# A change to a kernel

A Trainium2 kernel in raw Bass. Each change is traced through the code before it is run; then its result is given, and at the end why.

## The inputs

From the reference program:

~~~python
D_MODEL = 1024
BATCH = 1
SEQ = 256
DEPTH = 1
PLE_DIM = 256
D_POOL = 512
POOL_WINDOWS = (2, 4, 8, 16)
N_POOL_GROUPS = len(POOL_WINDOWS)
POOL_GROUP = D_POOL // N_POOL_GROUPS
D_ATTN = D_MODEL - D_POOL
N_HEADS = 8
HEAD_DIM = D_ATTN // N_HEADS
MOBA_BLOCK = 256
MOBA_TOPK = 3
Q_CHUNK = 32
NUM_BUCKETS = 32
MAX_DISTANCE = 128
D_FF = 2816
CONV_WIDTH = 3
EPS = 1e-6
D_IN = D_POOL + 3 * D_ATTN
DEPTH_2 = 2
N_MEM = 256
N_MIXERS = 3
HEAD_DIM_2 = 64
MIX_HEADS = 12
MIX_WIDTH = MIX_HEADS * HEAD_DIM_2
XA_HEADS = 4
XA_WIDTH = XA_HEADS * HEAD_DIM_2
OUT_IN = MIX_WIDTH + XA_WIDTH
ROPE_THETA = 500000.0
ROT_DIM = HEAD_DIM_2 // 4
LN_EPS = 1e-5
RMS_EPS = 1e-6
DEEPNORM_ALPHA = (2.0 * DEPTH_2) ** 0.25
DEEPNORM_BETA = (8.0 * DEPTH_2) ** -0.25
NSA_KV_HEADS = 4
NSA_GROUP = MIX_HEADS // NSA_KV_HEADS
NSA_KV_WIDTH = NSA_KV_HEADS * HEAD_DIM_2
CMP_LEN = 32
CMP_STRIDE = 16
CMP_HIDDEN = 128
SEL_BLOCK = 64
SEL_TOPK = 16
WINDOW = 512
NSA_QBLOCK = 32
MLA_Q_RANK = 256
def setup_inputs(seed=0):
    out = dict(first_inputs(seed))
    for name, value in second_inputs(seed + 1).items():
        if name != "x":
            out[name + "_2"] = value
    return out
def setup_inputs(seed=0):
    import zlib
    import numpy as np
    out = dict(_drawn_inputs(seed))
    spreads = {}
    factors = {'conv_b': 3.584,
     'nsa_cmp_pe_2': 6.227,
     'mla_q_norm_2': 8.0,
     'mla_kv_norm_2': 8.0,
     'moe_b_grp_2': 6.314,
     'moe_b_exp_2': 8.0}
    for name, (base, spread) in spreads.items():
        noise = np.random.default_rng([zlib.crc32(name.encode()), seed]).standard_normal(out[name].shape)
        drawn = base * np.exp(spread * noise) if base else spread * noise
        out[name] = __import__('jax').numpy.asarray(drawn.astype(out[name].dtype))
    for name, factor in factors.items():
        out[name] = (out[name] * factor).astype(out[name].dtype)
    return out
~~~

## The kernel

This version passes the check below. Parts that the changes do not touch are left out, as marked.

~~~python
from contextlib import ExitStack
import numpy as np
import concourse.bass as bass
from concourse import mybir
F32 = mybir.dt.float32
F32R = mybir.dt.float32r
I32 = mybir.dt.int32
ALU = mybir.AluOpType
ACT = mybir.ActivationFunctionType
AX = mybir.AxisListType
T, D = 256, 1024
KC = 8
BIG = 1.0e30
DFF = 2816
NJ = DFF // 128
ALPHA = 4.0 ** 0.25
CAP = 64
NCMP = 15
TWO_PI_INV = float(np.float32(1.0 / (2.0 * np.pi)))
MAGIC = float(1.5 * 2.0 ** 23)
def two_pi_parts():
    parts, rest = [], 2.0 * np.pi
    for _ in range(4):
        m, e = np.frexp(rest)
        p = np.ldexp(np.floor(m * 512.0) / 512.0, e)
        parts.append(float(p))
        rest -= p
    return parts
# ... lines 29 to 39 left out
    onehot = np.zeros((33, 384), np.float32)
    ok = dist >= 0
    onehot[bucket[ok], j[ok]] = -1.0
# ... lines 43 to 54 left out
    row = np.concatenate([inv, cnt.reshape(-1), rank])
    row = np.broadcast_to(row, (128, row.size))
# ... lines 57 to 61 left out
C_ID, C_MASK, C_COK, C_INV, C_CNT, C_RANK, C_FLIP, C_UP, C_ONE, C_IOTA = 0, 128, 384, 414, 438, 502, 506, 634, 762, 890
C_TWO = C_IOTA + CAP
C_ALL = C_TWO + CAP
class Queue:
    def __init__(self, sem, serial=False):
        self.sem, self.count, self.ops, self.seen = sem, 0, [], {}
        self.serial = serial
    def wait(self, *toks):
        for tok in toks:
            if tok is None:
                continue
            if isinstance(tok, list):
                self.wait(*tok)
                continue
            sem, n = tok
            if self.seen.get(sem.name, 0) < n:
                self.seen[sem.name] = n
                self.ops.append(("wait", sem, n))
    def do(self, fn, *toks, inc=True):
        self.wait(*toks)
        if self.serial and self.count:
            self.wait((self.sem, self.count))
        if not inc:
            self.ops.append(("op", fn, None, 0))
            return None
        self.count += 1
        self.ops.append(("op", fn, self.sem, 1))
        return (self.sem, self.count)
    def dma(self, fn, sem, *toks):
        self.wait(*toks)
        self.ops.append(("op", fn, sem, 16))
# ... lines 93 to 111 left out
    def __init__(self, ap):
        self.ap, self.free = ap, []
        Place.made.append(self)
class Slot:
    def __init__(self, ap, sems):
        self.ap, self.halves = ap, [Place(ap[:, 0:2048]), Place(ap[:, 2048:4096])]
        for h, s in zip(self.halves, sems):
            h.sem, h.n = s, 0
    def give(self, toks):
        for h in self.halves:
            h.free = list(toks)
    free = property(None, give)
class Ring:
    def __init__(self, places):
        self.places, self.at = places, 0
    def take(self):
        p = self.places[self.at % len(self.places)]
        self.at += 1
        return p
def build(nc, ins, out, const, onehot, scratch):
    ctx = ExitStack()
    Place.made.clear()
    with ctx:
        def sb(name, shape, dt=F32):
            return ctx.enter_context(nc.sbuf_tensor(name, shape, dt))
        def sem(name):
            return ctx.enter_context(nc.semaphore(name))
        PE, V, S, G, SP = (Queue(sem(n)) for n in ("s_pe", "s_dve", "s_act", "s_pool", "s_sp"))
        G.serial = V.serial = S.serial = True
        banks = [Place(ctx.enter_context(nc.psum_tensor(f"ps{i}", [128, 512], F32))) for i in range(8)]
        work = Ring(banks[0:4])
        acc = banks[4:8]
        NSLOT = 5
        slots = []
        for i in range(NSLOT):
            if i == NSLOT - 2:
                with ExitStack() as same:
                    cuts = Ring([Place([same.enter_context(nc.sbuf_tensor(f"{n}{j}", [128, 1024], F32R))
# ... lines 150 to 152 left out
        ahead = []
        def fetch(units):
            got = [stream(*u, halves=h) for u, h in units]
            ahead.extend(got)
        def fork(count, tok, short, long):
# ... lines 158 to 194 left out
            return join
        def stream(*parts, halves=False):
            if ahead:
                return ahead.pop(0)
            sl = (mring if halves else wring).take()
            toks = []
            for h, (dst, src) in zip(sl.halves, parts):
                SP.dma(lambda e, d=dst(sl.ap), s=src: e.dma_start(d, s), h.sem,
                       h.free if halves else [o.free for o in sl.halves])
                h.n += 16
                toks.append((h.sem, h.n))
            sl.free = []
            return sl, toks
        def cols(w, kc, n0, n):
            return (lambda a: a[:, 0:kc * n].rearrange("p (c n) -> p c n", c=kc),
                    w[:, n0:n0 + n].rearrange("(c p) n -> p c n", p=128))
        def wview(sl, kc, n):
            return sl.ap[:, 0:kc * n].rearrange("p (c n) -> p c n", c=kc)
        x = sb("x", [128, 2, D])
        with ExitStack() as same:
            hTr, yTr = (same.enter_context(nc.sbuf_tensor(n, [128, KC, T], F32R)) for n in ("hTr", "yTr"))
# ... lines 216 to 219 left out
        colv = sb("colv", [128, 112])
# ... lines 221 to 223 left out
        with ExitStack() as same:
            xgr = [same.enter_context(nc.sbuf_tensor(f"xgr{i}", [128, 2048], F32R)) for i in range(2)]
            whr = [same.enter_context(nc.sbuf_tensor(f"whr{i}", [128, 2, 512], F32R)) for i in range(4)]
            wlr = [same.enter_context(nc.sbuf_tensor(f"wlr{i}", [128, 2, 512], F32R)) for i in range(4)]
        with ExitStack() as same:
            h2h, h2l = (same.enter_context(nc.sbuf_tensor(n, [128, NJ, T], F32R)) for n in ("h2h", "h2l"))
# ... lines 230 to 235 left out
        mv = sb("mv", [128, 2, 2, T])
        wge = sb("wge", [128, 2, KC, 20])
        bge = sb("bge", [128, 2, 20])
        w2c = sb("w2c", [128, 2, 64])
# ... lines 240 to 243 left out
        def sm(n):
            a = small[:, sm_at[0]:sm_at[0] + n]
            sm_at[0] += n
            return a
        ar_at = [0]
        def ar(n):
            a = arena[:, ar_at[0]:ar_at[0] + n]
            ar_at[0] += n
            assert ar_at[0] <= 12360
            return a
        G_MIX, G_FFN, PSC, QN, KN, CW, CB = 0, 8, 16, 20, 22, 23, 89
        s_x, s_cst, s_mem, s_small = sem("s_x"), sem("s_cst"), sem("s_mem"), sem("s_small")
        s_early, s_bias, s_out = sem("s_early"), sem("s_bias"), sem("s_out")
        ar_at[0] = 0
        mem = ar(2 * D).rearrange("p (t d) -> p t d", t=2)
        memT = ar(KC * T).rearrange("p (c t) -> p c t", c=KC)
        qk1 = ar(8 * T).rearrange("p (g t) -> p g t", g=8)
        rows = ar(128)
        relx = ar(8)
        oh = ar(384)
        rb = ar(384)
        pes = ar(128)
        btab = ar(8 * 256).rearrange("p (h s) -> p h s", h=8)
        posi = sm(3).bitcast(I32)
        SP.dma(lambda e: e.dma_start(cst[:, :], const), s_cst)
        SP.dma(lambda e: e.dma_start(mem, ins["mem_2"][0].rearrange("(t p) d -> p t d", p=128)), s_mem)
        SP.dma(lambda e: e.dma_start(x[:, :, :], ins["x"][0].rearrange("(t p) d -> p t d", p=128)), s_x)
        early = 0
        at = 0
        for name, view in (("g_mix_pre", 8), ("g_ffn_pre", 8), ("pool_scale", 4), ("mla_q_norm_2", 2),
                           ("mla_kv_norm_2", 1), ("conv_w", 66), ("conv_b", 22)):
            src = ins[name]
            if name == "conv_w":
                src = src[0].rearrange("k (j p) -> (k j) p", p=128)
            else:
                src = src[0].rearrange("(j p) -> j p", p=128)
            S.dma(lambda e, a=at, v=view, s=src: e.dma_start(rows[a:a + v, :], s), s_early)
            at += view
            early += 16
        NROWS = at
        S.dma(lambda e: e.dma_start(relx[0:32, :], ins["rel_bias"]), s_early)
        S.dma(lambda e: e.dma_start(oh[0:33, :], onehot), s_early)
        for k in range(2):
            S.dma(lambda e, k=k: e.dma_start(pes[16 * k:16 * k + 16, :],
                                             ins["nsa_cmp_pe_2"][0, k].rearrange("(c q) d -> c (q d)", q=2)), s_early)
        early += 16 * 4
        pcol = ins["positions_2"].rearrange("a t -> t a")
        for t in range(2):
            S.dma(lambda e, t=t: e.dma_start(posi[:, t:t + 1], pcol[t * 128:t * 128 + 128, :]), s_early)
        S.dma(lambda e: e.dma_start(posi[0:NCMP, 2:3], pcol[31:256:16, :], allow_slow_non_contiguous=True), s_early)
        early += 16 * 3
        T_early = (s_early, early)
        T_cst, T_x, T_mem = (s_cst, 16), (s_x, 16), (s_mem, 16)
        ns = 0
        for i in range(2):
            S.dma(lambda e, i=i: e.dma_start(wge[:, i, :, 0:4],
                                             ins["moe_w_grp_2"][i].rearrange("(c p) n -> p c n", p=128)), s_small)
            S.dma(lambda e, i=i: e.dma_start(wge[:, i, :, 4:20],
                                             ins["moe_w_exp_2"][i].rearrange("(c p) n -> p c n", p=128)), s_small)
            S.dma(lambda e, i=i: e.dma_start(bge[:, i, 0:4], ins["moe_b_grp_2"][i].partition_broadcast(128)), s_small)
            S.dma(lambda e, i=i: e.dma_start(bge[:, i, 4:20], ins["moe_b_exp_2"][i].partition_broadcast(128)), s_small)
            S.dma(lambda e, i=i: e.dma_start(w2c[:, i, :], ins["nsa_cmp_w2_2"][0, i]), s_small)
            ns += 80
        wpool = ar(4 * 128).rearrange("p (g d) -> p g d", g=4)
        S.dma(lambda e: e.dma_start(wpool, ins["w_pool"][0].rearrange("g c d -> c g d")), s_small)
        ns += 16
        T_small = (s_small, ns)
        def gain(i, row):
            g = gains[i]
            G.dma(lambda e, a=g.ap, r=row: e.dma_start(a[:, :], r.partition_broadcast(128)), g.sem, g.free)
            g.n += 16
            g.free = []
            return g, (g.sem, g.n)
        gp, g0 = gain(0, ins["g_mix_pre"][0]), gain(1, ins["g_mix_post"][0])
        half_pow = sm(8)
        k_pow = G.do(lambda e: e.memset(half_pow, -0.5))
        def rsqrt(dst, src, eps, scale, tok):
            a = V.do(lambda e: e.tensor_scalar(dst, src, scale, eps, ALU.mult, ALU.add), tok)
            n = src.shape[-1]
            return G.do(lambda e: e.tensor_tensor(dst, dst, half_pow[:, 0:n], ALU.pow), a, k_pow)
        sq = sm(8)
        rstd = sm(4)
        mean = sm(4)
        flip = [0]
        def evac(dst, src, tok, scale=None, eng=None):
            if eng is None:
                flip[0] ^= 1
                eng = "S" if flip[0] else "V"
            if eng == "S":
                if scale is None:
                    return S.do(lambda e: e.copy(dst, src), tok)
                return S.do(lambda e: e.mul(dst, src, scale), tok)
            if scale is None:
                return V.do(lambda e: e.tensor_copy(dst, src), tok)
            return V.do(lambda e: e.tensor_scalar(dst, src, scale, None, ALU.mult), tok)
        def evac2(dst, src, tok, scale=None):
            hi, lo = dst
            if scale is None:
                a = S.do(lambda e: e.copy(hi, src), tok)
                return V.do(lambda e: e.tensor_tensor(lo, src, hi.bitcast(F32), ALU.subtract), a)
            a = S.do(lambda e: e.mul(hi, src, scale), tok)
            return V.do(lambda e: e.scalar_tensor_tensor(lo, src, scale, hi.bitcast(F32), ALU.mult, ALU.subtract), a)
        plan, cutq = [], []
        def split():
            if not plan:
                return
            u = plan[0]
            if u["at"] == 0:
                u["sl"], u["wt"] = stream(*u["parts"])
            j, m, sl, pc = u["at"], u["m"], u["sl"], cuts.take()
            hi, lo = (a[:, 0:m] for a in pc.ap)
            src = sl.ap[:, j * m:j * m + m]
            a = S.do(lambda e: e.copy(hi, src), u["wt"], pc.free)
            k = V.do(lambda e: e.tensor_tensor(lo, src, hi.bitcast(F32), ALU.subtract), a, u["wt"])
            u["at"] += 1
# ... lines 359 to 362 left out
        def start(units):
            plan.extend(dict(parts=p, m=m, n=n, at=0) for p, m, n in units)
            for _ in range(4):
                split()
        def by_cols(w, n0, n):
            return [cols(w, KC, n0, n)], 2 * n, KC // 2
        def three(out, l, r, first, last, group=False, inc=False):
            for i, (a, b) in enumerate(((0, 0), (0, 1), (1, 0))):
                d = PE.do(lambda e, a=a, b=b, i=i: e.matmul(out, l[a], r[b], start=first and i == 0, stop=last and i == 2,
                                                            skip_group_check=group), inc=inc and i == 2)
            return d
        def tok3(pair, ltok, n, use):
# ... lines 375 to 389 left out
            return d
        def feat3(pair, ltok, n, chunk, use):
            bks = [work.take() for _ in range(2)]
            PE.wait(ltok, *[b.free for b in bks])
            for j in range(KC // 2):
                pc, k = cutq.pop(0)
                PE.wait(k)
                ds = []
                for c in range(2):
                    for h in range(2):
                        for q in range(2):
                            o = q * n + chunk(c, h)
                            d = three(bks[c].ap[:, h * 256:h * 256 + 256], [a[:, o:o + 128] for a in pc.ap],
                                      [a[:, 2 * j + q, :] for a in pair], j == 0 and q == 0 and h == 0,
                                      j == 3 and q == 1 and h == 1, True, inc=h == 1 and q == 1)
                    ds.append(d)
                pc.free = [d]
                split()
            for c in range(2):
                bks[c].free = [use(c, bks[c].ap, ds[c])]
            return d
        def pairs(c, h):
            return (2 * c + h) * 128
        def turn_row(t, src, dst, tok, eng=None):
            res = []
            for c in range(2):
                bk = work.take()
                PE.wait(tok, bk.free, T_cst)
                for q in range(4):
                    d = PE.do(lambda e, b=bk.ap, q=q, kc=4 * c + q: e.transpose(
# ... lines 420 to 428 left out
            return res
        def turn(src, dst, toks):
            return turn_row(0, src, dst, toks[0]) + turn_row(1, src, dst, toks[1])
        def rms_row(t, src, tok, g, gtok):
            a = S.do(lambda e: e.activation(z[:, t, :], src[:, t, :], ACT.Square, accum_out=sq[:, t:t + 1]), tok)
            r = rsqrt(rstd[:, t:t + 1], sq[:, t:t + 1], 1e-6, 1.0 / D, a)
            k = V.do(lambda e: e.scalar_tensor_tensor(
                z[:, t, :], src[:, t, :], rstd[:, t:t + 1], g.ap[:, :], ALU.mult, ALU.mult), r, gtok)
            g.free = [k]
            return k
        def lin_tok(lT, ltok, kcs, w, n0, n, use):
            sl, wt = stream(cols(w, kcs, n0, n))
            wv = wview(sl, kcs, n)
            for t in range(2):
                bk = work.take()
                PE.wait(ltok, bk.free, wt)
                for k in range(kcs):
                    d = PE.do(lambda e, b=bk.ap, k=k, t=t: e.matmul(
                        b[:, 0:n], lT[:, k, t * 128:t * 128 + 128], wv[:, k, :],
                        start=(k == 0), stop=(k == kcs - 1)), inc=(k == kcs - 1))
                bk.free = [use(t, bk.ap, d)]
            sl.free = [d]
            return d
        def lin_feat(lT, ltok, kcs, w, n0, n, use):
            sl, wt = stream(cols(w, kcs, n0, n))
            wv = wview(sl, kcs, n)
            for c in range(n // 256):
                bk = work.take()
                PE.wait(ltok, bk.free, wt)
                for q in range(2):
                    for k in range(kcs):
                        d = PE.do(lambda e, b=bk.ap, k=k, q=q, c=c: e.matmul(
                            b[:, q * 256:q * 256 + 256], wv[:, k, (2 * c + q) * 128:(2 * c + q) * 128 + 128],
                            lT[:, k, :], start=(k == 0), stop=(k == kcs - 1)), inc=(q == 1 and k == kcs - 1))
                bk.free = [use(c, bk.ap, d)]
            sl.free = [d]
            return d
        def refill():
            while plan and len(cutq) < 4:
                split()
        def out_proj(pair, ltok, use, row):
            tok3(pair, ltok, 512, lambda t, b, tok: use(t, 0, b, tok))
            bks = [work.take() for _ in range(2)]
# ... lines 472 to 484 left out
        def rms_add_row(t, g, gtok, tok):
            a = V.do(lambda e: e.tensor_reduce(sq[:, 4 + t:5 + t], ss4[:, t, :], AX.X, ALU.add), tok)
            r = rsqrt(rstd[:, 2 + t:3 + t], sq[:, 4 + t:5 + t], 1e-6, 1.0 / D, a)
            k = V.do(lambda e: e.scalar_tensor_tensor(
                z[:, t, :], z[:, t, :], rstd[:, 2 + t:3 + t], g.ap[:, :], ALU.mult, ALU.mult), r, gtok)
            g.free = [k]
            return V.do(lambda e: e.tensor_tensor(x[:, t, :], x[:, t, :], z[:, t, :], ALU.add), k)
        ss4 = sm(4).rearrange("p (t h) -> p t h", t=2)
        def keep_sq(t, hf, b, tok):
            a = V.do(lambda e: e.tensor_copy(z[:, t, hf * 512:hf * 512 + 512], b[:, :]), tok)
            jk = Lb.take()
            k = S.do(lambda e: e.activation(jk.ap[:, :], z[:, t, hf * 512:hf * 512 + 512], ACT.Square,
                                            accum_out=ss4[:, t, hf:hf + 1]), a, jk.free)
            jk.free = [k]
            return k
        st = sm(24).rearrange("p (t h s) -> p t h s", t=2, h=2)
        mvv = sm(4).rearrange("p (t s) -> p t s", t=2)
        def add_stats(t, hf, b, tok):
            a = V.do(lambda e: e.scalar_tensor_tensor(
                z[:, t, hf * 512:hf * 512 + 512], x[:, t, hf * 512:hf * 512 + 512], ALPHA, b[:, :],
                ALU.mult, ALU.add), tok)
            V.do(lambda e: e.bn_stats(st[:, t, hf, :], z[:, t, hf * 512:hf * 512 + 512]), a)
            return a
        ln = {}
        def ln_load(i, jn):
            ln[i, jn] = gain(0, ins["ln_g_2"][i, jn]), gain(1, ins["ln_b_2"][i, jn])
        def ln_row(t, i, jn):
            (gg, gt), (gb, bt) = ln[i, jn]
            a = V.do(lambda e: e.bn_aggr(mvv[:, t, :], st[:, t, :, :].rearrange("p h s -> p (h s)")))
            r = rsqrt(rstd[:, t:t + 1], mvv[:, t, 1:2], 1e-5, 1.0, a)
            k = V.do(lambda e: e.tensor_scalar(z[:, t, :], z[:, t, :], mvv[:, t, 0:1], rstd[:, t:t + 1],
                                               ALU.subtract, ALU.mult), r)
            k = V.do(lambda e: e.tensor_tensor(z[:, t, :], z[:, t, :], gg.ap[:, :], ALU.mult), k, gt)
            q = V if t else G
            k2 = q.do(lambda e: e.tensor_tensor(x[:, t, :], z[:, t, :], gb.ap[:, :], ALU.add), k, bt)
            gg.free, gb.free = [k], [*gb.free, k2]
            return k2
        sbank, tbank, obank = Ring(banks[0:3]), Ring(banks[3:6]), Ring(banks[6:8])
        mrs = Ring([Place(sm(6)) for _ in range(4)])
        def attention(jobs, ready, pair_out):
            n = len(jobs)
            for i in range(n + 3):
# ... lines 527 to 582 left out
                if i >= 3:
# ... lines 584 to 588 left out
                    hp, t = j["half"] * 64, j["t"]
                    mm = [(j["v"][q][s], j["T"].ap[:, o * 128:o * 128 + 128]) for o, (q, s) in enumerate(j["todo"])]
                    mm += j.get("extra", [])
                    for o, (l, r) in enumerate(mm):
                        d = PE.do(lambda e, o=o, l=l, r=r, b=ob.ap, hp=hp, t=t, n=len(mm): e.matmul(
                            b[hp:hp + 64, t * 128:t * 128 + 128], l, r, start=(o == 0), stop=(o == n - 1)),
# ... lines 595 to 598 left out
        def pair_jobs(heads, make):
            jobs = []
            for h in range(heads):
                for t in range(2):
                    j = make(h, t)
                    j.update(t=t, half=h % 2, pair=h // 2, first=(h % 2 == 0 and t == 0), last=(h % 2 == 1 and t == 1))
                    jobs.append(j)
            return jobs
        def msk(t):
            return (mask[:, 128:256], 128) if t == 0 else (mask[:, 0:256], 256)
        T_memT = turn(mem, memT, [T_mem, T_mem])
        T_mk = []
        def mem_kv(i):
            w = ins["mem_w_kv_2"][i]
            def keep_k(c, b, tok, i=i):
                k = evac(mkT[:, i, :, :], b[:, :].rearrange("p (c t) -> p c t", c=2), tok)
                T_mk.append(k)
                return k
            def keep_v(t, b, tok, i=i):
                k = evac(mv[:, i, t, :], b[:, 0:256], tok)
                T_mk.append(k)
                return k
            lin_feat(memT, T_memT, KC, w, 0, 256, keep_k)
            T_mem_done = lin_tok(memT, T_memT, KC, w, 256, 256, keep_v)
        mem_kv(0)
        bk = work.take()
        PE.wait(T_early, T_cst)
        d1 = PE.do(lambda e, b=bk.ap: e.transpose(b[:, 0:NROWS], rows[0:NROWS, :], ident[0:NROWS, 0:NROWS]))
        T_col = V.do(lambda e, b=bk.ap: e.tensor_copy(colv[:, 0:NROWS], b[:, 0:NROWS]), d1)
        bk.free = [T_col]
        ang = sm(72).rearrange("p (k n) -> p k n", k=3)
        trig = sm(144).rearrange("p (q k n) -> p q k n", q=2, k=3)
        kk_ = sm(72).rearrange("p (k n) -> p k n", k=3)
        posf = sm(3)
        inv = cst[:, C_INV:C_INV + 24]
        a0 = V.do(lambda e: e.memset(posf, 0.0))
        V.do(lambda e: e.tensor_copy(posf[:, 0:2], posi[:, 0:2]), T_early, a0)
        a0 = V.do(lambda e: e.tensor_copy(posf[0:NCMP, 2:3], posi[0:NCMP, 2:3]))
        for k in range(3):
            a1 = V.do(lambda e, k=k: e.tensor_scalar(ang[:, k, :], inv, posf[:, k:k + 1], None, ALU.mult), a0, T_cst)
        for q, shift in ((0, 0.25), (1, 0.0)):
            b1 = V.do(lambda e, s=shift: e.tensor_scalar(kk_, ang, TWO_PI_INV, s, ALU.mult, ALU.add), a1)
            b1 = V.do(lambda e: e.tensor_scalar(kk_, kk_, MAGIC, None, ALU.add), b1)
            b1 = V.do(lambda e: e.tensor_scalar(kk_, kk_, MAGIC, None, ALU.subtract), b1)
            cur = ang
            for part in two_pi_parts():
                b1 = V.do(lambda e, q=q, c=cur, p=part: e.scalar_tensor_tensor(
                    trig[:, q, :, :], kk_, -p, c, ALU.mult, ALU.add), b1)
                cur = trig[:, q, :, :]
            if q == 0:
                b1 = V.do(lambda e: e.tensor_scalar(trig[:, 0, :, :], trig[:, 0, :, :], float(np.pi / 2), None,
                                                    ALU.add), b1)
            b1 = V.do(lambda e, q=q: e.tensor_scalar(trig[:, q, :, :], trig[:, q, :, :], 3.14159, -3.14159,
                                                     ALU.min, ALU.max), b1)
        T_trig = S.do(lambda e: e.activation(trig, trig, ACT.Sin), b1)
        def rope(x1, x2, k, lo, hi, heads, tmp, tok, p=128):
# ... lines 655 to 657 left out
                c, s = c.unsqueeze(1), s.unsqueeze(1)
            c, s = c.broadcast_to([p, *heads, n]), s.broadcast_to([p, *heads, n])
            V.wait(tok, T_trig)
            V.do(lambda e: e.tensor_tensor(tmp[0], x1, c, ALU.mult))
            V.do(lambda e: e.tensor_tensor(tmp[1], x2, s, ALU.mult))
            V.do(lambda e: e.tensor_tensor(tmp[2], x1, s, ALU.mult))
            a = V.do(lambda e: e.tensor_tensor(tmp[3], x2, c, ALU.mult))
            V.do(lambda e: e.tensor_tensor(x1, tmp[0], tmp[1], ALU.subtract), a)
            return V.do(lambda e: e.tensor_tensor(x2, tmp[2], tmp[3], ALU.add))
        a = G.do(lambda e: e.memset(relx[32:33, :], 1.0))
        bk = work.take()
        d = PE.do(lambda e, b=bk.ap: e.matmul(b[0:8, 0:384], relx[0:33, :], oh[0:33, :], start=True, stop=True),
                  T_early, a, bk.free)
        k = V.do(lambda e, b=bk.ap: e.tensor_copy(rb[0:8, :], b[0:8, 0:384]), d)
        bk.free = [k]
        S.dma(lambda e: e.dma_start(scratch, rb[0:8, :]), s_bias, k)
        for h in range(8):
            src = bass.AP(scratch.tensor, scratch.offset + h * 384, [[1, 128], [1, 256]])
            S.dma(lambda e, h=h, src=src: e.dma_start(qk1[:, h, :], src), s_bias, (s_bias, 16))
        T_hT = turn(z, (hTr, yTr), [rms_row(t, x, T_x, *gp) for t in range(2)])
        gf = gain(0, ins["g_ffn_pre"][0])
        w_in, w_up, w_down, w_n = ins["w_in"][0], ins["w_up"][0], ins["w_down"][0], ins["nsa_w_in_2"][0]
        start([by_cols(w_in, n0, 512) for n0 in (0, 512, 1024, 1536)]
              + [by_cols(ins["w_out"][0], n0, 512) for n0 in (0, 512)]
              + [([(lambda a, gv=gv: a[:, 0:4096].rearrange("p (c n) -> p c n", c=8)[:, :, gv * 256:gv * 256 + 256],
                    w_up[:, gv * DFF + u * 256:gv * DFF + u * 256 + 256].rearrange("(c p) n -> p c n", p=128))
                   for gv in range(2)], 1024, 4) for u in range(NJ // 2)]
              + [([(lambda a, n=n: a[:, 0:n * 1024].rearrange("p (c n) -> p c n", c=n),
                    w_down[u * 512:u * 512 + n * 128, :].rearrange("(c p) n -> p c n", p=128))], 1024, n)
                 for u, n in ((u, min(4, NJ - 4 * u)) for u in range(6))]
              + [by_cols(ins["w_ple_gate"][0], n0, 512) for n0 in (0, 512)]
              + [by_cols(w_n, c * 512, 512 if c < 5 else 36) for c in range(6)]
              + [by_cols(ins["w_out_2"][0], n0, 512) for n0 in (0, 512)])
        mem_kv(1)
        T_bias = []
        for c in range(4):
            bk = work.take()
            d = PE.do(lambda e, b=bk.ap, c=c: e.matmul(
                b[:, :], cst[:, C_FLIP:C_FLIP + 128], qk1[:, 2 * c:2 * c + 2, :], start=True, stop=True),
                (s_bias, 16 * 9), T_cst, bk.free)
            k = V.do(lambda e, b=bk.ap, c=c: e.tensor_copy(
                btab[:, 2 * c:2 * c + 2, :], b[:, :].rearrange("p (h s) -> p h s", h=2)), d)
# ... lines 700 to 702 left out
        bk = work.take()
        d = PE.do(lambda e, b=bk.ap: e.transpose(b[:, 0:32], pes[0:32, :], ident[0:32, 0:32]), bk.free)
        T_peT = V.do(lambda e, b=bk.ap: e.tensor_copy(peT, b[:, 0:32]), d)
        bk.free = [T_peT]
        cbias = sm(30).rearrange("p (t n) -> p t n", t=2)
        T_cb = V.do(lambda e: e.tensor_scalar(cbias, cok, -1.0, BIG, ALU.add, ALU.mult))
        uT = ar(4 * T).rearrange("p (g t) -> p g t", g=4)
        pA = ar(T)
        pB = ar(T)
        qT, kT = qk1[:, 0:4, :], qk1[:, 4:8, :]
        vt = ar(2 * 512).rearrange("p (t d) -> p t d", t=2)
        toks = {"u": [], "q": [], "k": [], "v": []}
        def keep(dst, key, scale=None):
            def use(c, b, tok):
                k = evac(dst[:, 2 * c:2 * c + 2, :], b[:, :].rearrange("p (c t) -> p c t", c=2),
                         [tok, T_bias], scale)
                toks[key].append(k)
                return k
            return use
# ... lines 722 to 724 left out
        def keep_vt(t, b, tok):
            k = evac(vt[:, t, :], b[:, :], tok)
            toks["v"].append(k)
            return k
        tok3((hTr, yTr), T_hT, 512, keep_vt)
        T_y = []
        def moba(h, t):
            w = 128 * (t + 1)
            r, c = 64 * (h % 2), h // 2
            bt = btab[:, h, 128:256] if t == 0 else btab[:, h, :]
            return dict(S=[(qT[r:r + 64, c, t * 128:t * 128 + 128], kT[r:r + 64, c, 0:w], w, bt, None)],
                        v=[[vt[:, s, h * 64:h * 64 + 64] for s in range(2)]])
        def moba_out(p, b, tok):
            k = evac2([yTr[:, 4 + p, :], hTr[:, 4 + p, :]], b[:, 0:256], tok)
            T_y.append(k)
            return k
        T_pool = []
        for g in range(4):
            src, tok = uT[:, g, :], toks["u"]
            for s in range(g + 1):
                sh = 1 << s
                dst = (pA, pB)[s % 2]
                G.do(lambda e, d=dst, c=src, sh=sh: e.tensor_copy(d[:, 0:sh], c[:, 0:sh]), tok)
                G.do(lambda e, d=dst, c=src, sh=sh: e.tensor_tensor(d[:, sh:T], c[:, sh:T], c[:, 0:T - sh], ALU.add))
                src = dst
            cn = cst[:, C_CNT + g * 16:C_CNT + g * 16 + 16]
            G.do(lambda e, c=src, cn=cn: e.tensor_tensor(c[:, 0:16], c[:, 0:16], cn, ALU.mult))
            G.do(lambda e, c=src, g=g: e.tensor_scalar(c[:, 16:T], c[:, 16:T], 0.5 ** (g + 1), None, ALU.mult))
            T_pool.append(G.do(lambda e, c=src, g=g: e.tensor_tensor(uT[:, g, :], c, uT[:, g, :], ALU.subtract)))
        V.wait(T_bias)
        attention(pair_jobs(8, moba), toks["q"] + toks["k"] + toks["v"], moba_out)
        for g in range(4):
            bk = work.take()
            d = PE.do(lambda e, b=bk.ap, g=g: e.matmul(b[:, 0:256], wpool[:, g, :], uT[:, g, :], start=True, stop=True),
                      T_pool[g], T_small, bk.free)
            k = evac2([yTr[:, g, :], hTr[:, g, :]], bk.ap[:, 0:256], [d, T_col], colv[:, PSC + g:PSC + g + 1])
            bk.free = [k]
            T_y.append(k)
        yk, T_h2 = [], []
        def keep_y(t, hf, b, tok):
            k = keep_sq(t, hf, b, tok)
            yk.append(k)
            return k
        def row_y(t):
            T_h2.append(rms_row(t, x, rms_add_row(t, *g0, yk), *gf))
        out_proj((yTr, hTr), T_y, keep_y, row_y)
        T_h2 = turn(z, (hTr, yTr), T_h2)
        refill()
        g1 = gain(1, ins["g_ffn_post"][0])
        ar_at[0] = 0
        ar_at[0] = 2 * NJ * T
        pT = ar(2 * T).rearrange("p (c t) -> p c t", c=2)
        ar_at[0] = 0
        sgm = ar(2 * D).rearrange("p (t d) -> p t d", t=2)
        zf = z[:, :, :].rearrange("p t d -> p (t d)")
        cbs = Ring([Place(zf[:, i * T:i * T + T]) for i in range(3)])
        gbs = Ring([Place(zf[:, (3 + i) * T:(3 + i) * T + T]) for i in range(3)])
        pin = zf[:, 6 * T:8 * T].rearrange("p (t d) -> p t d", t=2)
        s_p = sem("s_p")
        SP.dma(lambda e: e.dma_start(pin, ins["p"][0, 0].rearrange("(t p) d -> p t d", p=128)), s_p, T_h2)
        T_f = []
        for u in range(NJ // 2):
            def conv(q, b, d, u=u):
                j = 2 * u + q
                cb, gb = cbs.take(), gbs.take()
                w = [colv[:, CW + i * NJ + j:CW + i * NJ + j + 1] for i in range(3)]
                bias = colv[:, CB + j:CB + j + 1]
                c, g = cb.ap, gb.ap
                a = S.do(lambda e: e.activation(c, b[:, 0:256], ACT.Identity, bias=bias, scale=w[2]), d, cb.free, yk)
                a = V.do(lambda e: e.scalar_tensor_tensor(
                    c[:, 1:T], b[:, 0:T - 1], w[1], c[:, 1:T], ALU.mult, ALU.add), a)
                a = V.do(lambda e: e.scalar_tensor_tensor(
                    c[:, 2:T], b[:, 0:T - 2], w[0], c[:, 2:T], ALU.mult, ALU.add), a)
                a = S.do(lambda e: e.activation(g, c, ACT.Gelu_apprx_tanh), a, gb.free)
                cb.free = [a]
                free = V.do(lambda e: e.tensor_tensor(g, g, b[:, 256:512], ALU.mult), a)
                a = S.do(lambda e: e.copy(h2h[:, j, :], g), free)
                a = G.do(lambda e: e.tensor_tensor(h2l[:, j, :], g, h2h[:, j, :].bitcast(F32), ALU.subtract), a)
                gb.free = [a]
                T_f.append(a)
                return free
            feat3((hTr, yTr), T_h2, 512, lambda c, h: h * 256 + c * 128, conv)
        bk = work.take()
        PE.wait((s_p, 16), bk.free)
        for q in range(4):
            d = PE.do(lambda e, b=bk.ap, q=q: e.transpose(
                b[:, q * 128:q * 128 + 128], pin[:, q % 2, (q // 2) * 128:(q // 2) * 128 + 128], ident), inc=(q == 3))
        T_pT = evac(pT, bk.ap[:, :].rearrange("p (c t) -> p c t", c=2), d)
        bk.free = [T_pT]
        PE.wait(*[b.free for b in acc])
        def down_rows(j, pc, k, outs):
            PE.wait(k, T_f[j])
            for o in outs:
                t, hf = o // 2, o % 2
                d = three(acc[o].ap[:, :], [a[:, j, t * 128:t * 128 + 128] for a in (h2h, h2l)],
                          [a[:, hf * 512:hf * 512 + 512] for a in pc.ap], j == 0, j == NJ - 1, inc=o == outs[-1])
            return d
        for j in range(NJ - 4):
            pc, k = cutq.pop(0)
            pc.free = [down_rows(j, pc, k, range(4))]
# ... lines 825 to 827 left out
        for t in range(2):
            for q, (pc, k) in enumerate(pcs):
                d = down_rows(NJ - 4 + q, pc, k, (2 * t, 2 * t + 1))
            for hf in range(2):
                fk.append(keep_sq(t, hf, acc[2 * t + hf].ap, d))
# ... lines 833 to 836 left out
        ln_load(0, 0)
        T_x2T = turn(x, (hTr, yTr), T_x2)
        refill()
        def keep_sg(t, hf, b, tok):
            k = S.do(lambda e: e.activation(sgm[:, t, hf * 512:hf * 512 + 512], b[:, :], ACT.Sigmoid), tok)
            return k
        out_proj((hTr, yTr), T_x2T, keep_sg, lambda t: None)
        refill()
        T_sg = (S.sem, S.count)
# ... lines 846 to 863 left out
        sl.free = [d]
        def cross(i, xqT, tok):
            def make(h, t):
                r, c = 64 * (h % 2), h // 2
                return dict(S=[(xqT[r:r + 64, c, t * 128:t * 128 + 128], mkT[r:r + 64, i, c, :], 256, None, None)],
                            v=[[mv[:, i, s, h * 64:h * 64 + 64] for s in range(2)]])
            def fin(p, b, tok2):
                k = evac2([yTr[:, 6 + p, :], hTr[:, 6 + p, :]], b[:, 0:256], tok2)
                T_y.append(k)
                return k
            attention(pair_jobs(4, make), [*tok, *T_mk], fin)
        def turn_cols(src, c0, chunks, dst, tok, scale=None, step=128):
            res = []
            for c in range(0, chunks, 2):
# ... lines 878 to 902 left out
        def bc(a, n=4):
            return a.unsqueeze(2).broadcast_to([128, 2, n])
        def first_max(dst, src, mx, tok):
            a = V.do(lambda e: e.tensor_reduce(mx, src, AX.X, ALU.max), tok)
            a = V.do(lambda e: e.tensor_tensor(c4, src, bc(mx), ALU.is_equal), a)
            a = V.do(lambda e: e.tensor_tensor(c4, c4, rank, ALU.mult), a)
            a = V.do(lambda e: e.tensor_reduce(r2[4], c4, AX.X, ALU.max), a)
            return V.do(lambda e: e.tensor_tensor(dst, c4, bc(r2[4]), ALU.is_equal), a)
        most = sm(1)[0:1, :]
        most_i = sm(1).bitcast(I32)[0:1, :]
        pos = sm(32)
        def moe(i, tok, after):
            lgT = Lb.take()
            for t in range(2):
# ... lines 917 to 978 left out
            def unit(kind, ex):
                w = ins[{"g": "moe_w_gate_2", "u": "moe_w_up_2", "d": "moe_w_down_2"}[kind]][i, ex]
                n = w.shape[1]
                return [(lambda a, h=h: a[:, h * 2048:h * 2048 + 2048].rearrange("p (c n) -> p c n", n=n),
                         w[h * (w.shape[0] // 2):(h + 1) * (w.shape[0] // 2), :].rearrange("(c p) n -> p c n", p=128))
                        for h in range(2)]
# ... lines 985 to 990 left out
            def weights(kind, ex):
                assert todo.pop(0) == (kind, ex)
                sl, wt = stream(*unit(kind, ex), halves=True)
                return sl, wt, wview(sl, 4, 1024) if kind == "d" else wview(sl, KC, 512)
# ... lines 995 to 1024 left out
                    def keep():
                        v = xg.ap.rearrange("p (e k h s) -> p h k e s", e=2, k=KC, h=2)
                        b4 = bk.ap[:, :].rearrange("p (c e s) -> p c e s", c=4, e=2)
                        part = [[v[:, h, 4 * hf:4 * hf + 4, ee, :] for h in range(2)] for ee in range(2)]
                        for ee, (hi, lo) in enumerate(part):
                            k = S.do(lambda e, hi=hi, ee=ee: e.copy(hi, b4[:, :, ee, :]), d, xg.free)
                        V.wait(k)
                        for ee, (hi, lo) in enumerate(part):
                            k = V.do(lambda e, hi=hi, lo=lo, ee=ee: e.tensor_tensor(
                                lo, b4[:, :, ee, :], hi.bitcast(F32), ALU.subtract))
                        bk.free = [k]
                        ks.append(k)
                    return keep
                def way_back(p):
                    bk, bt = ur.take(), bts.take()
                    PE.wait(bk.free, kG)
                    for t in range(2):
                        d = PE.do(lambda e, b=bk.ap, t=t: e.transpose(
                            b[:, t * 128:t * 128 + 128], Pg4[:, t, 2 * p:2 * p + 2, :].rearrange("p e s -> p (e s)"),
                            ident), inc=(t == 1))
                    kb = evac(bt.ap, bk.ap[:, 0:256], [d, *bt.free], eng="S")
                    bk.free = [kb]
                    bts_of[p] = (bt, kb)
# ... lines 1048 to 1096 left out
                def scatter(p, ye, ky, bt, kb):
                    PE.wait(ky, kb)
                    if p == 0:
                        PE.wait(*[b.free for b in acc])
                    for o in range(4):
                        t, hf = o // 2, o % 2
                        d = PE.do(lambda e, o=o, t=t, hf=hf: e.matmul(
                            acc[o].ap[:, :], bt.ap[:, t * 128:t * 128 + 128], ye.ap[:, hf * 512:hf * 512 + 512],
                            start=(p == 0), stop=(p == 7)), inc=(o == 3))
                    ye.free, bt.free = [d], [d]
# ... lines 1107 to 1249 left out
        NP = 2600
# ... lines 1251 to 1265 left out
            def keep_pj(t, b, tok, c=c, n=n):
                k = evac(pj[:, t, c * 512:c * 512 + n], b[:, 0:n], [tok, *T_ar])
                pv.append(k)
                return k
# ... lines 1270 to 1340 left out
        bk = work.take()
# ... lines 1342 to 1346 left out
        bk.free = [T_kcT]
# ... lines 1348 to 1392 left out
        def nsa(h, t):
            mk, w = msk(t)
            r, c, kv = 64 * (h % 2), h // 2, h // 3
            q = qT2[r:r + 64, c, t * 128:t * 128 + 128]
            return dict(
                S=[(q, ksT[r:r + 64, kv + 1 - h % 2, 0:w], w, mk, sgt[:, t, 3 * h + 1:3 * h + 2]),
                   (q, kwT[r:r + 64, kv + 1 - h % 2, 0:w], w, mk, sgt[:, t, 3 * h + 2:3 * h + 3])],
                v=[[pj[:, s, 1536 + kv * 64:1536 + kv * 64 + 64] for s in range(2)],
                   [pj[:, s, 2048 + kv * 64:2048 + kv * 64 + 64] for s in range(2)]],
                extra=[(kcm[1][0:NCMP, kv, :], PcT[h][0:NCMP, t * 128:t * 128 + 128])])
        def mix_out(p, b, tok):
            k = evac2([yTr[:, p, :], hTr[:, p, :]], b[:, 0:256], tok)
            T_y.append(k)
            return k
# ... lines 1407 to 1409 left out
        def join(i):
            def use(t, hf, b, tok):
                return add_stats(t, hf, b, tok)
            res = []
            out_proj((yTr, hTr), list(T_y), use, lambda t: res.append(ln_row(t, i, 0)))
            ln_load(i, 1)
            return res
# ... lines 1417 to 1449 left out
            def keep_pm(t, b, tok, n0=n0, n=n):
                k = evac(pm[:, t, n0:n0 + n], b[:, 0:n], [tok, *T_xb])
                pv2.append(k)
                return k
# ... lines 1454 to 1462 left out
        jk.free = [a]
# ... lines 1464 to 1474 left out
        bk = work.take()
# ... lines 1476 to 1482 left out
        bk.free = [k]
        T_cq.append(k)
        bk = work.take()
# ... lines 1486 to 1491 left out
        bk.free = [k]
# ... lines 1493 to 1543 left out
        def mla(h, t):
            mk, w = msk(t)
            return dict(S=[(qT3[0:96, h, t * 128:t * 128 + 128], kT3[0:96, h, 0:w], w, mk, None)],
                        v=[[vm[:, s, h, :] for s in range(2)]])
# ... lines 1548 to 1552 left out
        for t in range(2):
            SP.dma(lambda e, t=t: e.dma_start(out[0, t * 128:t * 128 + 128, :], x[:, t, :]), s_out, T_fin[t])
        SP.wait((s_out, 32))
        block = ctx.enter_context(nc.Block())
        @block.sync
        def _(e):
            SP.emit(e)
        @block.tensor
        def _(e):
            PE.emit(e)
        @block.vector
        def _(e):
            V.emit(e)
        @block.scalar
        def _(e):
            S.emit(e)
        @block.gpsimd
        def _(e):
            G.emit(e)
_INS = ["x", "p", "rel_bias", "g_mix_pre", "g_mix_post", "g_ffn_pre", "g_ffn_post", "w_in", "w_pool", "pool_scale",
# ... lines 1573 to 1576 left out
def kernel(**inputs):
# ... lines 1578 to 1583 left out
    def give(name, a):
        arrays[name] = a
        return nc.dram_tensor(name, a.shape, _mybir.dt.from_np(a.dtype), kind="ExternalInput").ap()
    for name in _INS:
        args[name] = give(f"in_{name}", _np.ascontiguousarray(inputs[name]))
    cst, onehot = constants()
    cst_d, oh_d = give("const_rows", cst), give("const_onehot", onehot)
    scratch = nc.dram_tensor("bias_rows", (8, 384), F32, kind="Internal").ap()
    out = nc.dram_tensor("out", (1, T, D), F32, kind="ExternalOutput").ap()
# ... lines 1593 to 1596 left out
~~~

## The check

Each version is built for the chip and then run in the instruction-level simulator with its race detector on. The run must end, and the outputs must be finite and agree with the reference within bounds. A version can fail by a data race, a semaphore race, a deadlock, NaN or inf, wrong values, a read of memory that it has not written, or a refusal by the build. The simulator fills memory that was never written with NaN and refuses most reads of bytes that still belong to an earlier tile. The race detector takes semaphore waits and drains, with what follows from them, as order. Queue order serves between TensorE's matmuls and transposes, except in the row-tile case below; on another engine it does not order a compute instruction's write after an earlier compute instruction's read, whatever the distance. It also counts as data races, when nothing orders them, two engines on one PSUM bank and 32-partition quadrant, reads included; two matmuls from different row tiles of one tiling mode into one bank and quadrant; and two Pool instructions in which different Q7 cores both read or both write the same 16 partitions, the cores being counted from each operand's start partition. A wait on an engine's compute instruction covers its earlier compute instructions. Most reads of SBUF or PSUM bytes last written under another tensor's name are refused, padding included.

## Change 1, to the kernel above

~~~diff
--- before.py
+++ after.py
@@ -267,6 +267,7 @@
         posi = sm(3).bitcast(I32)
         SP.dma(lambda e: e.dma_start(cst[:, :], const), s_cst)
         SP.dma(lambda e: e.dma_start(mem, ins["mem_2"][0].rearrange("(t p) d -> p t d", p=128)), s_mem)
+        fetch([([cols(ins["mem_w_kv_2"][0], KC, 0, 256)], False)])
         SP.dma(lambda e: e.dma_start(x[:, :, :], ins["x"][0].rearrange("(t p) d -> p t d", p=128)), s_x)
         early = 0
         at = 0
@@ -277,20 +278,20 @@
                 src = src[0].rearrange("k (j p) -> (k j) p", p=128)
             else:
                 src = src[0].rearrange("(j p) -> j p", p=128)
-            S.dma(lambda e, a=at, v=view, s=src: e.dma_start(rows[a:a + v, :], s), s_early)
+            SP.dma(lambda e, a=at, v=view, s=src: e.dma_start(rows[a:a + v, :], s), s_early)
             at += view
             early += 16
         NROWS = at
-        S.dma(lambda e: e.dma_start(relx[0:32, :], ins["rel_bias"]), s_early)
-        S.dma(lambda e: e.dma_start(oh[0:33, :], onehot), s_early)
+        SP.dma(lambda e: e.dma_start(relx[0:32, :], ins["rel_bias"]), s_early)
+        SP.dma(lambda e: e.dma_start(oh[0:33, :], onehot), s_early)
         for k in range(2):
-            S.dma(lambda e, k=k: e.dma_start(pes[16 * k:16 * k + 16, :],
+            SP.dma(lambda e, k=k: e.dma_start(pes[16 * k:16 * k + 16, :],
                                              ins["nsa_cmp_pe_2"][0, k].rearrange("(c q) d -> c (q d)", q=2)), s_early)
         early += 16 * 4
         pcol = ins["positions_2"].rearrange("a t -> t a")
         for t in range(2):
-            S.dma(lambda e, t=t: e.dma_start(posi[:, t:t + 1], pcol[t * 128:t * 128 + 128, :]), s_early)
-        S.dma(lambda e: e.dma_start(posi[0:NCMP, 2:3], pcol[31:256:16, :], allow_slow_non_contiguous=True), s_early)
+            SP.dma(lambda e, t=t: e.dma_start(posi[:, t:t + 1], pcol[t * 128:t * 128 + 128, :]), s_early)
+        SP.dma(lambda e: e.dma_start(posi[0:NCMP, 2:3], pcol[31:256:16, :], allow_slow_non_contiguous=True), s_early)
         early += 16 * 3
         T_early = (s_early, early)
         T_cst, T_x, T_mem = (s_cst, 16), (s_x, 16), (s_mem, 16)
@@ -308,13 +309,12 @@
         S.dma(lambda e: e.dma_start(wpool, ins["w_pool"][0].rearrange("g c d -> c g d")), s_small)
         ns += 16
         T_small = (s_small, ns)
-        def gain(i, row):
+        def gain(i, row, after=None):
             g = gains[i]
-            G.dma(lambda e, a=g.ap, r=row: e.dma_start(a[:, :], r.partition_broadcast(128)), g.sem, g.free)
+            G.dma(lambda e, a=g.ap, r=row: e.dma_start(a[:, :], r.partition_broadcast(128)), g.sem, g.free, after)
             g.n += 16
             g.free = []
             return g, (g.sem, g.n)
-        gp, g0 = gain(0, ins["g_mix_pre"][0]), gain(1, ins["g_mix_post"][0])
         half_pow = sm(8)
         k_pow = G.do(lambda e: e.memset(half_pow, -0.5))
         def rsqrt(dst, src, eps, scale, tok):
@@ -620,7 +620,10 @@
                 return k
             lin_feat(memT, T_memT, KC, w, 0, 256, keep_k)
             T_mem_done = lin_tok(memT, T_memT, KC, w, 256, 256, keep_v)
+        gp = gain(0, ins["g_mix_pre"][0], T_mem)
+        T_z = [rms_row(t, x, T_x, *gp) for t in range(2)]
         mem_kv(0)
+        T_hT = turn(z, (hTr, yTr), T_z)
         bk = work.take()
         PE.wait(T_early, T_cst)
         d1 = PE.do(lambda e, b=bk.ap: e.transpose(b[:, 0:NROWS], rows[0:NROWS, :], ident[0:NROWS, 0:NROWS]))
@@ -670,12 +673,11 @@
                   T_early, a, bk.free)
         k = V.do(lambda e, b=bk.ap: e.tensor_copy(rb[0:8, :], b[0:8, 0:384]), d)
         bk.free = [k]
-        S.dma(lambda e: e.dma_start(scratch, rb[0:8, :]), s_bias, k)
+        G.dma(lambda e: e.dma_start(scratch, rb[0:8, :]), s_bias, k)
         for h in range(8):
             src = bass.AP(scratch.tensor, scratch.offset + h * 384, [[1, 128], [1, 256]])
-            S.dma(lambda e, h=h, src=src: e.dma_start(qk1[:, h, :], src), s_bias, (s_bias, 16))
-        T_hT = turn(z, (hTr, yTr), [rms_row(t, x, T_x, *gp) for t in range(2)])
-        gf = gain(0, ins["g_ffn_pre"][0])
+            G.dma(lambda e, h=h, src=src: e.dma_start(qk1[:, h, :], src), s_bias, (s_bias, 16))
+        g0, gf = gain(1, ins["g_mix_post"][0]), gain(0, ins["g_ffn_pre"][0])
         w_in, w_up, w_down, w_n = ins["w_in"][0], ins["w_up"][0], ins["w_down"][0], ins["nsa_w_in_2"][0]
         start([by_cols(w_in, n0, 512) for n0 in (0, 512, 1024, 1536)]
               + [by_cols(ins["w_out"][0], n0, 512) for n0 in (0, 512)]
@@ -783,27 +785,39 @@
         s_p = sem("s_p")
         SP.dma(lambda e: e.dma_start(pin, ins["p"][0, 0].rearrange("(t p) d -> p t d", p=128)), s_p, T_h2)
         T_f = []
-        for u in range(NJ // 2):
-            def conv(q, b, d, u=u):
+        def conv(u, two):
+            at = []
+            for q, (b, d, free) in enumerate(two):
                 j = 2 * u + q
-                cb, gb = cbs.take(), gbs.take()
                 w = [colv[:, CW + i * NJ + j:CW + i * NJ + j + 1] for i in range(3)]
-                bias = colv[:, CB + j:CB + j + 1]
-                c, g = cb.ap, gb.ap
-                a = S.do(lambda e: e.activation(c, b[:, 0:256], ACT.Identity, bias=bias, scale=w[2]), d, cb.free, yk)
-                a = V.do(lambda e: e.scalar_tensor_tensor(
-                    c[:, 1:T], b[:, 0:T - 1], w[1], c[:, 1:T], ALU.mult, ALU.add), a)
-                a = V.do(lambda e: e.scalar_tensor_tensor(
-                    c[:, 2:T], b[:, 0:T - 2], w[0], c[:, 2:T], ALU.mult, ALU.add), a)
-                a = S.do(lambda e: e.activation(g, c, ACT.Gelu_apprx_tanh), a, gb.free)
-                cb.free = [a]
-                free = V.do(lambda e: e.tensor_tensor(g, g, b[:, 256:512], ALU.mult), a)
-                a = S.do(lambda e: e.copy(h2h[:, j, :], g), free)
-                a = G.do(lambda e: e.tensor_tensor(h2l[:, j, :], g, h2h[:, j, :].bitcast(F32), ALU.subtract), a)
+                at.append((j, b, d, free, cbs.take(), gbs.take(), w, colv[:, CB + j:CB + j + 1]))
+            k = [S.do(lambda e, b=b, c=cb.ap, w=w, bias=bias: e.activation(
+                c, b[:, 0:256], ACT.Identity, bias=bias, scale=w[2]), d, cb.free, T_col)
+                for j, b, d, free, cb, gb, w, bias in at]
+            for sh in (1, 2):
+                k = [V.do(lambda e, b=b, c=cb.ap, w=w, sh=sh: e.scalar_tensor_tensor(
+                    c[:, sh:T], b[:, 0:T - sh], w[2 - sh], c[:, sh:T], ALU.mult, ALU.add), k[q])
+                    for q, (j, b, d, free, cb, gb, w, bias) in enumerate(at)]
+            k = [S.do(lambda e, c=cb.ap, g=gb.ap: e.activation(g, c, ACT.Gelu_apprx_tanh), k[q], gb.free)
+                 for q, (j, b, d, free, cb, gb, w, bias) in enumerate(at)]
+            for q, (j, b, d, free, cb, gb, w, bias) in enumerate(at):
+                cb.free = [k[q]]
+                k[q] = V.do(lambda e, b=b, g=gb.ap: e.tensor_tensor(g, g, b[:, 256:512], ALU.mult), k[q])
+                free.append(k[q])
+            for q, (j, b, d, free, cb, gb, w, bias) in enumerate(at):
+                a = S.do(lambda e, j=j, g=gb.ap: e.copy(h2h[:, j, :], g), k[q])
+                a = G.do(lambda e, j=j, g=gb.ap: e.tensor_tensor(
+                    h2l[:, j, :], g, h2h[:, j, :].bitcast(F32), ALU.subtract), a)
                 gb.free = [a]
                 T_f.append(a)
-                return free
-            feat3((hTr, yTr), T_h2, 512, lambda c, h: h * 256 + c * 128, conv)
+        for u in range(NJ // 2):
+            two = []
+            def take(c, b, d, u=u, two=two):
+                two.append((b, d, []))
+                if c == 1:
+                    conv(u, two)
+                return two[c][2]
+            feat3((hTr, yTr), T_h2, 512, lambda c, h: h * 256 + c * 128, take)
         bk = work.take()
         PE.wait((s_p, 16), bk.free)
         for q in range(4):
~~~

### Trace

1. The diff, hunk by hunk.
 - H1: `fetch` of `mem_w_kv_2[0]` columns 0 to 255 is queued on SP before `x`, through `ahead` and a `wring` slot.
 - H2: fourteen DMAs on `s_early` move from the S queue to SP. They fill `rows`, `relx`, `oh`, `pes` and `posi`.
 - H3: `gain` takes `after`, and the early `gp, g0` loads go.
 - H4: `gp` is loaded after `T_mem`. The two `rms_row` calls precede `mem_kv(0)`, and `T_hT = turn(...)` follows it, before the `rows` transpose.
 - H5: the `scratch` store and the eight `qk1` loads move from S to G. The old `T_hT` line goes, and `g0`, `gf` are loaded there.
 - H6: `conv` handles two banks at once, `take` collects them, and the `yk` wait becomes `T_col`. It touches `cbs`, `gbs`, the `work` banks, `h2h` and `h2l`.

2. H1: does the prefetched slot reach the right consumer? `ahead` is empty, so `stream` takes a slot and `fetch` appends one entry. `turn(mem, ...)` calls no `stream`. The next call is `lin_feat(memT, T_memT, KC, w, 0, 256, keep_k)`, with the same columns and `kcs=8`, and `if ahead: return ahead.pop(0)` hands it over. The slot definition is in left-out lines 150 to 152. The following `lin_tok` finds `ahead` empty and takes the next slot.

3. H2: does the count on `s_early` hold? Seven row loads give 112, `16 * 4` gives 176 and `16 * 3` gives 224, matching 7+2+2+3 = 14 DMAs. Readers of `rows`, `posi` and `relx` wait for `T_early`, the full 224. By the Trainium skill's page on DMA bandwidth and descriptors, only the full total means that all data landed, and 224 is that total. `pes` is read by PE after it waited for `T_early` at the `rows` transpose. The G memset touches `relx[32:33]`, while the DMA writes rows 0 to 31.

4. H3/H4: does `gain(0, ..., T_mem)` order correctly? `T_mem` is a tuple, which `wait` unpacks; `after=None` is skipped. The G queue runs: memset of `half_pow`, wait for `s_mem` 16, gp DMA, then two `pow` operations, each waiting for V. V's scaling waits for that `pow` and for `gtok`. Nothing that G waits for here needs the later V operation, so there is no cycle. `z` is written by S Square, then by V through `r`, and PE reads it through `T_z`. `mem_kv(0)` names neither `z` nor `hTr`.

5. H4, PSUM banks. `work = Ring(banks[0:4])` starts at 0. `turn(mem, memT, ...)` is two `turn_row` calls with two takes each: banks 0, 1, 2, 3. In `mem_kv(0)`, `lin_feat` has `n // 256 = 1` trip: bank 0. `lin_tok` has t=0 and t=1: banks 1 and 2. Before the change, the next take was bank 3 for the `rows` transpose.
 That transpose is guarded only by `PE.wait(T_early, T_cst)`, with no `bk.free`. In the old order bank 3 was last read by an evacuation of `T_memT`, and PE had passed `PE.wait(ltok, bk.free, wt)` with `ltok = T_memT`. That closed the old order.

6. The same place after the change. The new `T_hT = turn(z, (hTr, yTr), T_z)` takes banks 3, 0, 1, 2 (ring positions 7 to 10). The `rows` transpose then takes position 11, which is bank 3 again. Bank 3 now holds the first four transposes of row 0 of `z`, and its reader is the split evacuation into `hTr` and `yTr`.
 Has PE waited for that evacuation by any route? Its waits inside the turn are:
 - row 0, c=0, bank 3: `tok = T_z[0]`, plus the `free` left by the `memT` turn;
 - row 0, c=1, bank 0: `free` from `keep_k`;
 - row 1, c=0, bank 1: `T_z[1]`, and `free` from `keep_v` at t=0;
 - row 1, c=1, bank 2: `free` from `keep_v` at t=1.
 All of these tokens belong to S or V instructions queued before the `T_hT` evacuations, so no semaphore count reached through them covers the new reads of bank 3. `T_early` counts SP DMAs and `T_cst` another one; neither follows an evacuation.

7. Could the unseen part of `turn_row` hold PE back? Lines 420 to 428 are left out. The printed head shows the pattern: PE waits at the start of each bank, and results are returned in `res` for callers to wait for. The first PE wait for `T_hT` in printed code is in the later `tok3`/`feat3` work. The finding depends on the evacuation being on S or V, which it must be, since TensorE, GpSimd and DMA cannot read PSUM.

8. What does the overlap touch? `e.transpose(b[:, 0:NROWS], rows[0:NROWS, :], ...)` has NROWS = 8+8+4+2+1+66+22 = 111, so it writes 128 partitions by columns 0 to 110 of bank 3. The evacuation reads columns of the same bank. The Trainium skill's page on PSUM says a TensorE write and a ScalarE or VectorE read on one bank and quadrant at once are a collision, and the bytes overlap as well. The order of the V queue (evacuation before `T_col`) does not restrain PE. A slow `T_early` might separate the two in time, but the detector counts only waits and drains.

9. H5: the G store waits for `k`, then the loads wait for `(s_bias, 16)` while only the store is in flight; the total is 144 = `16 * 9`. `relx` takes `bk.free` in its own wait. `gf` reuses gain slot 0 with `g.free = [k]` from row 1, so its DMA follows the last V read of `gp`. `g0` is first read far later, through its token.

10. H6: is dropping `yk` safe? The first Identity activation waits for `d` of `feat3`, whose PE part waited for `T_h2`, and those evacuations follow PE's reads of `z`. That covers `keep_sq` and `rms_row`. For c=0 `take` returns an empty list that `conv` fills at c=1, before PE waits for the bank again; `wait` descends into nested lists. Each `cbs` ring has three places and two are taken, so a pair is distinct: u=0 takes 0 and 1, u=1 takes 2 and 0, u=10 takes 2 and 0. `w[2 - sh]` gives `w[1]`, then `w[0]`. Lambdas bind their values by default arguments. `T_f` still grows in `j` order.

11. Weighing. Queues, counts and the reworked `conv` hold. The one fault is the unguarded reuse of bank 3 by the `rows` transpose: the moved turn placed a fresh reader on that bank and nothing makes PE wait for it. It comes early in the kernel and involves no hang. The forecast is a data race between PE's write and the evacuation's read.

Verdict before the run: it fails with a data race (chance of passing: 4 in 100).

### Result

The version failed with a data race.

~~~text
PsumBankConflict: PSUM bank conflict (core 0): Activation READ(ps3) and the earlier PE WRITE(ps3) both use PSUM bank 3, partitions 0-31, and nothing orders them: the earlier instruction is PE instruction #65 and engine Activation is only synchronized with PE instructions through #52.
Prior Instruction I-894 :  PE Matmult wait:S[s_early]>=224 out=[dt.float32@ps3_set:[[512, 128], [1, 111]]] in=[dt.float32@cst_set:[[1018, 111], [1, 111]], dt.float32@arena_set+6144:[[12360, 111], [1, 128]]] start_tensor_calc=True stop_tensor_calc=True is_transpose=True tile_size=(128, 128) tile_position=(0, 0)  update:S[s_pe]++1
Current Instruction I-14273 : ACT TensorCopy wait:S[s_act]>=6 out=[dt.float32r@hTr_set:[[2048, 128], [256, 4], [1, 128]]] in=[dt.float32@ps3_set:[[512, 128], [1, 512]]]  update:S[s_act]++1
~~~

## Trying a fix

Step 6 found this fault. I-894, PE instruction #65, is the `rows` transpose: it waits for `s_early` 224 and writes 111 columns of `ps3`. I-14273 is the Activation copy of all 512 columns into `hTr`, synchronized with PE only through #52. The transpose must wait for `bk.free`.

~~~diff
--- before.py
+++ after.py
@@ -626,5 +626,5 @@
         T_hT = turn(z, (hTr, yTr), T_z)
         bk = work.take()
-        PE.wait(T_early, T_cst)
+        PE.wait(T_early, T_cst, bk.free)
         d1 = PE.do(lambda e, b=bk.ap: e.transpose(b[:, 0:NROWS], rows[0:NROWS, :], ident[0:NROWS, 0:NROWS]))
         T_col = V.do(lambda e, b=bk.ap: e.tensor_copy(colv[:, 0:NROWS], b[:, 0:NROWS]), d1)
~~~

PE now waits for the tokens that the turn left on bank 3, which likely cover both the Activation copy and the Vector subtraction. Those evacuations depend only on transposes already queued, so the wait adds no cycle and changes no count or space. The later `relx` and `pes` uses already pass `bk.free`. The remaining risk is a second fault in the moved DMAs or in `conv`, which stopped runs could hide. Chance of passing: 90 in 100.

The patched version passed the check.

The pass confirms that `bk.free` orders the `rows` transpose after bank 3's evacuations; the patched version was not run on a chip. This cures the fault and gives up only the unsafe overlap. "Must wait for `bk.free`" is too strong: waiting for `T_hT` would also order it. "Depend only on transposes" leaves out earlier serial S and V work. The Vector subtraction was guessed from left-out lines. No hunk was tested alone.

## Why change 1 failed

The rule is in the check's text: two engines on one PSUM bank and 32-partition quadrant need an order. In the starting kernel this transpose also lacked `bk.free`, but PE had awaited bank 3's last reader through `T_memT`, as `ltok` in `mem_kv(0)`.

A chip could be harmed too, if the timing lets the write come early: an early write replaces data not yet read, and the Trainium skill's PSUM page says overlapping accesses raise `PSUM_COLLISION` and give wrong reads. Not run on a chip.

The trace in hindsight. The forecast of a data race was right. Step 6 decided it by counting ring positions 7 to 10 for the moved turn and 11 for the `rows` transpose; step 5 named what had protected the old order. Step 7 leaned on the partly left-out `turn_row`; the message settles that an Activation read is one of bank 3's readers. The patched version keeps all six hunks, and its pass settles the doubts about them for the simulator only. No second fault showed.

To carry over. When a block that takes buffers from a ring is moved ahead of another user, recount which bank each later `take()` returns, and check that a user without its own `bk.free` wait is still covered by some wait on that bank's new last readers, or on an instruction ordered after them.
